# A change to a kernel

A Trainium2 kernel in Tile. Each change is traced through the code before it is run; then its result is given, and at the end why.

## The inputs

From the reference program:

~~~python
D_MODEL = 1024
BATCH = 1
SEQ = 1024
DEPTH = 2
GRID_W = 64
CTX_LEN = 256
N_MIXERS = 3
EPS = 1e-6
F32 = jnp.float32
M_EXPAND = 2
M_DI = M_EXPAND * D_MODEL
M_HEADDIM = 64
M_NH = M_DI // M_HEADDIM
M_NG = 8
M_HPG = M_NH // M_NG
M_NS = 128
M_CONV_W = 5
M_CHUNK = 128
M_CONV_CH = M_DI + 2 * M_NG * M_NS
M_IN = M_DI + M_CONV_CH + 2 * M_NH
A_HEADDIM = 64
A_NH = D_MODEL // A_HEADDIM
A_NKV = 4
A_REP = A_NH // A_NKV
A_W = A_NH * A_HEADDIM
A_KW = A_NKV * A_HEADDIM
A_IN = 2 * A_W + 2 * A_KW
A_QBLOCK = 128
ROPE_BASE = 10000.0
S_DI = D_MODEL
S_GROUP = 16
S_NG = S_DI // S_GROUP
S_P = 64
N_A = (DEPTH + N_MIXERS - 1) // N_MIXERS
N_B = (DEPTH + N_MIXERS - 2) // N_MIXERS
N_C = DEPTH // N_MIXERS
kernel_name = 'hybrid_ssd_gqa_s5_diffusion_trunk'
~~~

The reference program's inputs, by name, type and shape:

~~~text
x: float32 [1, 1024, 1024]
c: float32 [1, 1024]
ctx: float32 [1, 256, 1024]
c_ctx: float32 [1024]
norm_w: float32 [2, 1024]
mod_w: float32 [2, 1024, 3072]
mod_b: float32 [2, 3072]
final_norm_w: float32 [1024]
m_in_w: float32 [1, 1024, 6208]
m_conv_w: float32 [1, 5, 4096]
m_conv_b: float32 [1, 4096]
m_a_log: float32 [1, 2, 32]
m_dt_bias: float32 [1, 2, 32]
m_d: float32 [1, 32]
m_norm_w: float32 [1, 2048]
m_out_w: float32 [1, 2048, 1024]
a_in_w: float32 [1, 1024, 2560]
a_q_norm: float32 [1, 64]
a_k_norm: float32 [1, 64]
a_out_w: float32 [1, 1024, 1024]
s_in_w: float32 [0, 1024, 2048]
s_lambda_re: float32 [0, 2, 64, 64]
s_lambda_im: float32 [0, 2, 64, 64]
s_log_step: float32 [0, 2, 64]
s_b_re: float32 [0, 2, 64, 64, 16]
s_b_im: float32 [0, 2, 64, 64, 16]
s_c_re: float32 [0, 2, 64, 16, 64]
s_c_im: float32 [0, 2, 64, 16, 64]
s_d: float32 [0, 1024]
s_glu_w: float32 [0, 1024, 1024]
s_glu_b: float32 [0, 1024]
s_out_w: float32 [0, 1024, 1024]
~~~

## The kernel

This version passes the check below. Parts that the changes do not touch are left out, as marked.

~~~python
import heapq
from contextlib import ExitStack
from types import SimpleNamespace
import concourse.bass as bass
import concourse.tile as tile
from concourse import mybir
FT = mybir.dt.float32
FR = mybir.dt.float32r
I32 = mybir.dt.int32
AF = mybir.ActivationFunctionType
OP = mybir.AluOpType
AX = mybir.AxisListType
PSUM = bass.MemoryType.PSUM
DRAM = bass.MemoryType.DRAM
D = 1024
NT = 10
TOK = 128 * NT
KT = D // 128
EPS = 1e-6
NEVER = -1e30
# ... lines 21 to 23 left out
BLOCKS = ((0, 2), (2, 6), (6, 10))
# ... lines 25 to 28 left out
ORDER = [("c", 0, q) for q in range(4)] + [("z", 0, 0)]
for g_ in range(1, 8):
    ORDER += [("c", g_, 0), ("c", g_, 1), ("z", 0, 0)] + [("z", 0, 0)] * (g_ in (2, 4, 6)) + [("c", g_, 2), ("c", g_, 3)]
ORDER += [("z", 0, 0)] * 5
NCH, NLAB = 6, 3
URGENT, LATE, DT_RANK = 30., 40., 15.
SWITCH = {"ACT": (8., 1.28), "PE": (15., .2)}
LINK, MOVE, LAND = .5, .9, 2.6
ANY = ("tc", "wparts", "pj", "sc", "dn", "tr", "ob", "sq", "ss", "xn", "rot", "xd")
BORD = (1, 0, 9, 8, 7, 6, 5, 4, 3, 2)
ORDER3 = [("q", 0, range(2, 6)), ("gate",), ("q", 0, range(6, 10)), ("gate",), ("kv", 2, range(0, 5)), ("gate",), ("kv", 2, range(5, 10)),
          ("gate",), ("gate",), ("maxima", 0), ("gate",), ("gate",), ("gate",), ("q", 1, range(2, 6)),
          ("maxima", 1), ("gate",), ("gate",), ("gate",), ("q", 1, range(6, 10))] + [("gate",)] * 5
# ... lines 42 to 48 stand in the diff
    def count(self, ring):
        return self.turns[ring] - 1
    def turn(self, name):
        self.turns[name] = self.turns.get(name, 0) + 1
        return self.turns[name] % 2
    def op(self, eng, f, after=(), rank=0., us=.38, takes=(), uses=(), table=None, move=MOVE, small=False):
        takes = [(h, sum(x.ring == h.ring for x in takes[:i])) for i, h in enumerate(takes)]
        holds = list({id(h): h for h in (*(h for h, _ in takes), *uses)}.values())
        o = SimpleNamespace(eng=eng, f=f, after=[a for a in after if a], rank=rank, us=us, takes=takes, holds=holds,
                            table=table, end=None, n=len(self.ops), move=.05 if small else move)
        for h in holds:
            h.users += 1
        self.ops.append(o)
        return o
    def order(self):
        todo = {}
        for o in self.ops:
            todo.setdefault(o.eng, []).append(o)
        for q in todo.values():
            q.sort(key=lambda o: (o.rank, o.n))
        busy, table, moved, now, started, events = {e: 0. for e in todo}, {}, 0., 0., [], [0.]
        ends = []
        while any(todo.values()):
            now = heapq.heappop(events)
            while ends and ends[0][0] <= now + 1e-9:
                for h in heapq.heappop(ends)[2].holds:
                    h.users -= 1
                    if not h.users:
                        self.free[h.ring] += 1
            for e, q in todo.items():
                if busy[e] > now + 1e-9:
                    continue
                best = None
                for o in q:
                    if best and o.rank > best[0]:
                        break
                    if any(a.end is None or a.end + (0. if a.eng == e else LINK) > now + 1e-9 for a in o.after):
                        continue
# ... lines 87 to 93 stand in the diff
                    continue
                o = best[1]
                q.remove(o)
                for h, _ in o.takes:
                    self.free[h.ring] -= 1
# ... lines 99 to 105 stand in the diff
                    moved = max(moved, o.end) + o.move
                    o.end = moved + LAND
                started.append(o)
                heapq.heappush(ends, (o.end, o.n, o))
                for x in (busy[e], o.end, o.end + LINK):
                    heapq.heappush(events, x)
        return [o.f for o in started]
def tok0(c):
    return c * 128 + (2 if c >= 2 else 0)
def rows(ap, parts):
    return bass.AP(tensor=ap.tensor, offset=ap.offset, ap=[[0, parts]] + [list(d) for d in ap.ap])
def flat(ap):
    return ap.rearrange("p a b -> p (a b)")
def emit(tc, A, out):
    nc = tc.nc
    V, S, G, T, Q = nc.vector, nc.scalar, nc.gpsimd, nc.tensor, nc.sync
    left, right = ExitStack(), ExitStack()
    P0 = left.enter_context(tc.tile_pool(name="p0", bufs=1))
    DR = left.enter_context(tc.tile_pool(name="dr", bufs=1, space=DRAM))
    BIG = right.enter_context(tc.tile_pool(name="big", bufs=1, side="right"))
    def scratch(name, shape):
        return DR.tile(shape, FT, name=name)
    la_d = scratch("la_d", [NT, 64, 128])
# ... lines 129 to 136 left out
        T.matmul(o, lh, rh, start=first, stop=False)
        T.matmul(o, lh, rl, start=False, stop=False)
        T.matmul(o, ll, rh, start=False, stop=last)
# ... lines 140 to 151 left out
        def load(self, src, w=None):
# ... lines 153 to 157 left out
    ident = P0.tile([128, 128], FT, name="ident")
    G.affine_select(ident, ones, [[1, 128]], OP.is_equal, 0.0, base=0, channel_multiplier=-1)
# ... lines 160 to 173 left out
    def rsq(pool, ssq, width, tag, bufs=3):
# ... lines 175 to 177 left out
        G.tensor_tensor(r, r, mhalf.to_broadcast([128, n]), op=OP.pow)
        return r
    def mod_cols(i, shift, scale):
        V.tensor_copy(shcol[i], shift)
        V.scalar_tensor_tensor(gcol[i], scale, 1.0, normw[:, i, :, None].to_broadcast([128, KT, 2]),
# ... lines 183 to 185 left out
    WR = Ring(BIG, 2, 4)
    ssd, ssd_ps = ExitStack(), ExitStack()
    PS = ssd_ps.enter_context(tc.tile_pool(name="ps1", bufs=1, space=PSUM))
    PSN = {"pj": 2, "tc": 2, "st": 1, "yd": 2, "yo": 1}
    def psum(tag, shape):
        return PS.tile(shape, FT, tag=tag, bufs=PSN[tag], name=tag)
    CH = ssd.enter_context(tc.tile_pool(name="ch", bufs=NCH))
    SM = ssd.enter_context(tc.tile_pool(name="sm", bufs=1))
    u_t = SM.tile([128, 2, NT, 32], FT, name="u_t")
    te_t = SM.tile([128, 2, NT, 32], FT, name="te_t")
    dec_t = SM.tile([128, NT, 2, 32], FT, name="dec_t")
    dskip = SM.tile([128, 16], FT, name="dskip")
    dtb = SM.tile([128, 1], FT, name="dtbias")
    dtbias = dtb[64:128]
    a_bc = SM.tile([128, 64], FT, name="a_bc")
    UB = ssd.enter_context(tc.tile_pool(name="ub", bufs=1))
    ub = [UB.tile([128, UW], FT, name=f"ub{i}") for i in range(2)]
    for b in ub:
        G.memset(b[:, 0:2], 0.0)
# ... lines 205 to 211 stand in the diff
            if begun:
                begun.pop().close()
            st = ExitStack()
            begun.append(st)
            pool["now"] = st.enter_context(tc.tile_pool(name=name, bufs=1, **kw))
        return swap
    first = [plan.op("-", change("su"), us=0.)]
    X = {}
    def small(rank, dst, src):
        return plan.op("SP", lambda: Q.dma_start(dst, src), [], rank, small=True)
    def sums():
        hold = [plan.hold(n) for n in ("st", "yo", "yd")]
        t, last = {}, None
        bias = P0.tile([128, 2, 16], FT, name="modbc")
        b = small(-990, bias, A["mod_bc"])
        for i in range(32):
            ch, kt = divmod(i, KT)
            hp = plan.hold("piece")
            def bring(i=i, ch=ch, kt=kt):
                if i == 0:
                    X["spare"] = BIG.tile([128, KT * TOK], FT, tag="inh", name="spare")
                w = X["spare"][:, (i % 20) * 512:(i % 20 + 1) * 512]
                Q.dma_start(w, A["mod_w"][0, kt * 128:(kt + 1) * 128, ch * 512:(ch + 1) * 512])
            def product(i=i, ch=ch, kt=kt):
                if i == 0:
                    t["p"] = [psum(n, [128, 4, 2]) for n in ("st", "yo", "yd", "yd")]
# ... lines 238 to 251 left out
    def normalised(t, rank):
        hold, x = plan.hold("ch" if t < NCH else "xt"), {}
        js = plan.hold("junk")
        def bring():
            x["t"] = CH.tile([128, CW], FT, tag="ch", name="xt")[:, 0:D] if t < NCH else \
                pool["now"].tile([128, D], FT, tag="xt", bufs=4, name="xt")
            Q.dma_start(x["t"], A["ctx"][t * 128:(t + 1) * 128, :] if t < 2 else A["x"][(t - 2) * 128:(t - 1) * 128, :])
        def square():
            x["s"] = pool["now"].tile([128, 1], FT, tag="ssq", bufs=4, name="ssq")
            S.activation(pool["now"].tile([128, D], FT, tag="junk", bufs=1, name="junk"), x["t"], AF.Square, accum_out=x["s"])
# ... lines 262 to 267 left out
        a = plan.op("POOL", lambda: G.tensor_tensor(x["r"], x["r"], mhalf, op=OP.pow), [a], rank, .55)
        a = plan.op("DVE", lambda: V.tensor_scalar(x["t"], x["t"], x["r"], None, op0=OP.mult), [a], rank, 1.0, uses=[hold])
        return x, hold, a
    def modulated(b, xs, cols, rank):
        lo, hi = NBLK[b]
        n, j = hi - lo, int(lo == 0)
        for kt in range(KT):
            bank, raw, t = plan.hold("tc"), plan.hold("raw"), {}
            def turn(kt=kt, t=t):
                t["p"] = psum("tc", [128, 512])
                for i, x in enumerate(xs):
                    T.transpose(t["p"][:, i * 128:(i + 1) * 128], x[0]["t"][:, kt * 128:(kt + 1) * 128], ident)
# ... lines 280 to 307 left out
    second = [plan.op("-", change("su2", reuse_waits="tile"), list(ready_in.values()), us=0.)]
# ... lines 309 to 315 left out
        Y[name] = pool["now"].tile(shape, FT, name=name)
        return Y[name]
    def step_sizes():
        raw, parts = plan.hold("wraw"), [plan.hold("wparts") for _ in range(2)]
        t = {}
        def bring():
            t["w"] = WR.raw_tile()
            Q.dma_start(t["w"], A["w_dt"])
# ... lines 324 to 331 left out
        ws = []
# ... lines 333 to 335 left out
        done = []
        for b, (lo, hi) in enumerate(NBLK):
            bank, p, last = plan.hold("pj"), {}, None
            w5 = hi - lo > 256
            for kt in range(KT):
                def product(kt=kt, p=p, lo=lo, hi=hi):
# ... lines 342 to 351 left out
            def bias(b=b, p=p, lo=lo, hi=hi):
# ... lines 353 to 360 left out
    def decays(a):
        cs = []
        for c0, c1 in ((0, 8), (8, 10)):
            bank, t = plan.hold("tc"), {}
            def turn(c0=c0, c1=c1, t=t):
                t["p"] = psum("tc", [128, 8, 2, 32])
                for c in range(c0, c1):
                    T.transpose(flat(t["p"][:, c - c0]), Y["dv"][:, c * 128:(c + 1) * 128], ident[0:64, 0:64])
# ... lines 369 to 436 left out
        a = step("DVE", lambda: V.tensor_tensor(te_t, te_t, Y["lnd"], op=OP.add), te + [ln], .82)
        te = step("ACT", lambda: S.activation(te_t, te_t, AF.Exp), [a], .76, table="exp")
        u = step("DVE", lambda: V.tensor_tensor(u_t, Y["lnd"], Y["la"], op=OP.subtract), las + [ln], .82)
        lac = step("DVE", lambda: V.tensor_copy(tab("lac", [128, NT, 2, 32]).rearrange("p c d h -> p d c h"), Y["la"]), las, .5)
        ls, es = [], []
        for c0, c1 in ((0, 4), (4, 8), (8, 10)):
            bank, t = plan.hold("tc"), {}
            def turn(c0=c0, c1=c1, t=t):
                t["p"] = psum("tc", [64, 4, 128])
                for c in range(c0, c1):
                    T.transpose(t["p"][:, c - c0, :], Y["lac"][:, c].rearrange("p d h -> p (d h)"), ident)
# ... lines 448 to 451 left out
            def expo(c0=c0, c1=c1, t=t):
                if not c0:
                    tab("eT", [64, NT, 128])
                S.activation(Y["eT"][:, c0:c1], t["p"][:, :c1 - c0], AF.Exp)
# ... lines 456 to 461 left out
    te_op, u_op, la_op, e_op, dec_ops = decays(step_sizes())
    third = [plan.op("-", change("sp", reuse_waits="tile"), [la_op, e_op, te_op, u_op] + dec_ops, us=0.)]
    def load(src, after=(), rank=0., raws="wraw"):
        raw, parts, t = plan.hold(raws), plan.hold("wparts"), {}
        odd = plan.turn("wlo")
        def bring():
            t["w"] = WR.raw_tile()
            Q.dma_start(t["w"], src)
        def high():
            t["hi"] = BIG.tile([128, 512], FR, tag="whi", bufs=4, name="whi")
            t["lo"] = BIG.tile([128, 512], FR, tag="wlo", bufs=4, name="wlo")
            S.activation(t["hi"], t["w"], AF.Copy)
        def low():
            (G if odd else V).tensor_tensor(t["lo"], t["w"], t["hi"].bitcast(FT), op=OP.subtract)
        a = plan.op("SP", bring, after, rank - 40, takes=[raw])
        a = plan.op("ACT", high, [a], rank - 30, .627, takes=[parts], uses=[raw])
        a = plan.op(*(("POOL", low, [a], rank - 30, 1.44) if odd else ("DVE", low, [a], rank - 30, .80)),
                    uses=[raw, parts])
        return t, parts, a
    def project(ct, rank):
        w = [load(A["w_in"][ct, :, h * 512:(h + 1) * 512], rank=rank + .1 * h) for h in range(2)]
        for b, (lo, hi) in enumerate(NBLK):
            bank, t, last = plan.hold("pj"), {}, None
            def product(kt, t=t, lo=lo, hi=hi):
                if kt == 0:
                    t["p"] = psum("pj", [128, 512])[:, :hi - lo]
                k = slice((kt % 4) * 128, (kt % 4 + 1) * 128)
                ws = w[kt // 4][0]
                mm3(t["p"], ws["hi"][:, k], ws["lo"][:, k], X["inh"][:, kt, lo:hi], X["inl"][:, kt, lo:hi], kt == 0,
# ... lines 491 to 497 stand in the diff
        i, evs = plan.count("ub"), []
        for lo, hi, pt, bank, mm in project(16 + ct, rank):
            def evict(lo=lo, hi=hi, pt=pt):
                o = 2 if lo == 0 else 4
                S.activation(ub[i % 2][:, lo + o:hi + o], pt["p"], AF.Copy)
            evs.append(plan.op("ACT", evict, [mm] + evs[:1], rank - 1e4, .585 if hi - lo > 256 else .375,
                               takes=[u] if lo == 0 else [], uses=[u, bank]))
        def first():
            t["a"] = CH.tile([128, CW], FT, tag="ch", name="acc")
            S.activation(t["a"], ub[i % 2][:, 0:CW], AF.Copy, scale=convw[:, ct, 0:1])
        def tap(k):
            V.scalar_tensor_tensor(t["a"], ub[i % 2][:, k:k + CW], convw[:, ct, k:k + 1], t["a"], op0=OP.mult, op1=OP.add)
        a = plan.op("ACT", first, evs + [rest[0]], rank - URGENT, 1.364, takes=[out], uses=[u])
        for k in range(1, 5):
            a = plan.op("DVE", lambda k=k: tap(k), [a], rank - URGENT, 1.70, uses=[u, out])
        a = plan.op("ACT", lambda: S.activation(t["a"], t["a"], AF.Silu, bias=convb[:, ct:ct + 1]), [a, rest[1]], rank - URGENT, 1.367,
                    uses=[out], table="silu")
        return t, out, a
    def z_tile(zt, rank):
        for lo, hi, pt, bank, mm in project(zt, rank):
# ... lines 518 to 521 left out
            a = plan.op("ACT", gate, [mm], rank - 1e4, .594 if hi - lo > 256 else .382, takes=[hold], uses=[bank], table="silu")
            plan.op("SP", lambda lo=lo, hi=hi, t=t: (S if zt > 13 else Q).dma_start(z_d[zt, :, lo:hi], t["z"]), [a], rank, uses=[hold])
    def mix(g, chs, rank):
        (x0, hx0, ax0), (x1, hx1, ax1), (bt, hb, ab), (ct, hc, ac) = chs
        xs, hx = (x0, x1), (hx0, hx1)
        h4 = slice(4 * g, 4 * g + 4)
        seq = [0.]
        def op(eng, f, after, us, **kw):
            seq[0] += .01
            return plan.op(eng, f, after, rank + seq[0], us, **kw)
        s = {}
# ... lines 533 to 571 stand in the diff
                    S.activation(s["PV"][:, 0], t["st"], AF.Copy)
                pv[0] = op("ACT", keep, mms, .604, takes=[hPV], uses=[bank, hPV])
            else:
                ht = plan.hold("tm")
                def decay():
                    t["tm"] = pool["now"].tile([128, 2, 4, 64], FT, tag="tm", bufs=1, name="tm")
                    G.tensor_tensor(t["tm"], s["PV"][:, i - 1], dec_t[:, i, :, h4][:, :, :, None].to_broadcast([128, 2, 4, 64]),
                                    op=OP.mult)
# ... lines 580 to 635 stand in the diff
            n, t0 = (c1 - c0) * 128, tok0(c0)
            bk["x"] = []
            for q in range(2):
                def add(q=q):
                    x = xs[q]["a"][:, t0:t0 + n]
                    V.scalar_tensor_tensor(x, x, dskip[:, 2 * g + q:2 * g + q + 1], bk["yd"][q][:, :n], op0=OP.mult, op1=OP.add)
                bk["x"].append(op("DVE", add, bk["ops"] + [r[0] for r in ready.values()] + [r[1] for r in ready.values()],
                                  .85 if n > 256 else .55, uses=[bk["h"], hx[q]]))
        def y_out(bi, q):
            bk = blocks[bi]
            c0, c1 = bk["c"]
            n, t0, k0, prev = (c1 - c0) * 128, tok0(c0), c0 * 128, None
            t = {}
            for d in range(2):
                he, hy = plan.hold("es"), plan.hold("yo")
                cs = [(c, c if d == 0 else STEP_B[c]) for c in range(c0, c1)]
                cs = [(c, i) for c, i in cs if i]
                lo, hi = (cs[0][0] - c0) * 128, (cs[-1][0] + 1 - c0) * 128
                def bring(d=d):
                    t["e", d] = pool["now"].tile([128, 512], FT, tag="es", bufs=3, name="es")
                    for j in range(2):
                        src = bass.AP(tensor=e_d.tensor, offset=e_d.offset + (d * 32 + 4 * g + 2 * q + j) * TOK + c0 * 128,
                                      ap=[[0, 64], [1, n]])
                        Q.dma_start(t["e", d][j * 64:(j + 1) * 64, :n], src)
                def outer(d=d, cs=cs):
                    t["y"] = psum("yo", [128, 512])
                    for c, i in cs:
                        T.matmul(t["y"][:, (c - c0) * 128:(c - c0 + 1) * 128], flat(s["PV"][:, i - 1, d, 2 * q:2 * q + 2, :]),
                                 ct["a"][:, tok0(c):tok0(c) + 128], start=True, stop=True)
# ... lines 665 to 671 stand in the diff
                if bi == 0:
                    eng, E, us = "DVE", V, .30
                def add(d=d, E=E, lo=lo, hi=hi):
                    o = t["e", d][:, lo:hi]
                    E.tensor_tensor(o, o, xs[q]["a"][:, t0 + lo:t0 + hi] if bi == 0 or d == 0 else t["e", 0], op=OP.add)
                a = op(eng, add, [a, bk["x"][q]] if prev is None or bi == 0 else [a, prev[0]], us,
                       uses=[he, hx[q]] + ([prev[1]] if prev and bi else []))
                prev = (a, he)
                if bi == 0 or d == 1:
# ... lines 681 to 696 stand in the diff
        for bi in (1, 2):
            for q in range(2):
                y_out(bi, q)
    LATER = [(0, 4), (0, 5)] + [(1, i) for i in range(6)]
    macc = [UB.tile([128, 512], FT, name=f"macc{j}") for j in range(2)]
    done = [None]
    def mod_later(n, q, rank):
        i, ch = LATER[n]
        both = range(1 + (n < 6))
        for kt in (2 * q, 2 * q + 1):
            raw, t = plan.hold("mraw"), {}
            def bring(kt=kt, t=t):
                t["w"] = pool["now"].tile([128, 512], FT, tag="mraw", bufs=2, name="mraw")
                Q.dma_start(t["w"], A["mod_w"][i, kt * 128:(kt + 1) * 128, ch * 512:(ch + 1) * 512])
# ... lines 711 to 715 left out
            a = plan.op("SP", bring, third, rank - 20, takes=[raw])
            for j in both:
                done[0] = plan.op("DVE", lambda j=j, f=add: f(j), [a, done[0]], rank, .92, uses=[raw])
# ... lines 719 to 721 left out
        def bias():
            t["r"] = pool["now"].tile([128, 512], FT, tag="mraw", bufs=2, name="mr")
# ... lines 724 to 726 left out
        for j in both:
# ... lines 728 to 731 left out
            def high(j=j, w=w):
                w["hi"] = BIG.tile([128, 512], FR, tag="whi", bufs=4, name="whi")
                w["lo"] = BIG.tile([128, 512], FR, tag="wlo", bufs=4, name="wlo")
                S.activation(w["hi"], macc[j], AF.Copy)
            def low(j=j, w=w):
                V.tensor_tensor(w["lo"], macc[j], w["hi"].bitcast(FT), op=OP.subtract)
            def total(w=w):
                w["p"] = psum("tc", [128, 512])
                T.matmul(w["p"], onesr, w["hi"], start=True, stop=False)
                T.matmul(w["p"], onesr, w["lo"], start=False, stop=True)
            def keep(k=k, w=w):
                S.activation(t["r"][k:k + 1], w["p"][k:k + 1], AF.Copy)
            def store(j=j, k=k):
                Q.dma_start(m_d[j:j + 1, n * 512:(n + 1) * 512], t["r"][k:k + 1])
            a = plan.op("DVE", plus, [b, done[0]], rank, .70, uses=[hr])
            a = plan.op("ACT", high, [a], rank, .627, takes=[hp])
            a = plan.op("DVE", low, [a], rank, .80, uses=[hp])
            last.append(a)
            a = plan.op("PE", total, [a], rank, .47, takes=[bank], uses=[hp])
            a = plan.op("ACT", keep, [a], rank, .59, uses=[bank, hr])
            plan.op("SP", store, [a], rank, uses=[hr])
        done[0] = last[-1]
    chs, rank, zts = {}, 0., iter(range(16))
    for kind, g, q in ORDER:
        rank += 10
        if kind == "z":
            z_tile(next(zts), rank)
            continue
        chs.setdefault(g, []).append(conv_tile((2 * g, 2 * g + 1, 16 + g, 24 + g)[q], rank))
# ... lines 761 to 766 stand in the diff
    begun.pop().close()
    ssd.close()
    ssd_ps.close()
    p2, p2_ps = ExitStack(), ExitStack()
    PS = p2_ps.enter_context(tc.tile_pool(name="ps2", bufs=1, space=PSUM, reuse_waits="tile"))
    M2 = p2.enter_context(tc.tile_pool(name="m2", bufs=1, reuse_waits="tile"))
    work = [M2.tile([128, 5, 1024], FT, tag=n, name=f"work{n}") for n in ("kh", "kl")]
    work.append(M2.tile([128, 3, 1024], FT, tag="vv", name="workvv"))
    def psum(tag, shape):
        return PS.tile(shape, FT, tag=tag, bufs={"ob": 6, "tr": 2}[tag], name=tag)
    with ExitStack() as st:
        S2 = st.enter_context(tc.tile_pool(name="s2", bufs=1, reuse_waits="tile"))
# ... lines 779 to 783 left out
        rings = {n + str(i): 1 for n, k in (("y", 3), ("yh", 3), ("raw", 6), ("h1", 5), ("x2", 2), ("w", 2)) for i in range(k)}
        plan = Plan({**rings, "wa": 4, "wb": 4, "wraw": 2, "ob": 6, "tr": 2, "graw": 2, "wg": 4, "sq": 2, "ss": 4, "xn": 3, "rot": 2, "xd": 4,
# ... lines 786 to 788 left out
        def context_rows():
            a = [plan.op("SP", lambda i=i: Q.dma_start(rt1[2 * i:2 * i + 2], m_d[:, (i + 1) * 1024:(i + 2) * 1024]), [], 125, small=True)
                 for i in range(2)]
            gs = [plan.op("SP", lambda j=j: Q.dma_start(gts[j], rows(m_d[j, 0:1024], 128)), [], 126, move=1.75) for j in range(2)]
            hold, t = plan.hold("tr"), {}
            def turn():
                t["p"] = psum("tr", [128, KT, 4])
                for kt in range(KT):
                    T.transpose(t["p"][:, kt, :], rt1[:, kt * 128:(kt + 1) * 128], ident[0:4, 0:4])
# ... lines 798 to 800 left out
        def weights(b, kt, h, R):
            n = (b * 16 + kt) * 2 + h
            ring, own = ("wb", R2) if kt % 2 and n > 3 else ("wa", WR)
            raw, parts, t = plan.hold(f"raw{n % 6}" if n > 1 else "wraw"), plan.hold(ring), {}
            def bring():
                t["w"] = raw6[n % 6] if n > 1 else WR.raw_tile()
                Q.dma_start(t["w"], A["m_out_w"][kt * 128:(kt + 1) * 128, h * 512:(h + 1) * 512])
            def high():
                t["hi"] = own.pool.tile([128, 512], FR, tag="whi", bufs=4, name="whi")
                t["lo"] = own.pool.tile([128, 512], FR, tag="wlo", bufs=4, name="wlo")
                S.activation(t["hi"], t["w"], AF.Copy)
            def low(E):
                E.tensor_tensor(t["lo"], t["w"], t["hi"].bitcast(FT), op=OP.subtract)
# ... lines 814 to 818 left out
        def gated(b, kt, R):
# ... lines 820 to 822 left out
            hy, hh, t = plan.hold(f"y{k}"), plan.hold(f"yh{k}"), {}
            acc = work[1][:, 3, (b == 1) * 512:((b == 1) + 1) * 512][:, :n]
            def bring():
                for n_, d in (("yt", y_d), ("zt", z_d)):
                    t[n_] = S2.tile([128, 512], FT, tag=f"{n_}{k}", bufs=1, name=n_)[:, :n]
                    Q.dma_start(t[n_], d[kt, :, b0 * 128:b1 * 128])
# ... lines 829 to 838 left out
            a = plan.op("POOL", lambda: G.tensor_tensor(t["yt"], t["yt"], t["zt"], op=OP.mult), [a], R - 40, 1.47 if wide else 1.27, uses=[hy])
# ... lines 840 to 849 left out
        def products(b):
# ... lines 851 to 853 left out
            for kt in range(16):
                R = 1000 * b + 20 * kt
                y, hh, ly = gated(b, kt, R)
                ws = [weights(b, kt, h, R) for h in range(2)]
                for t in range(b0, b1):
                    def product(t=t, kt=kt, y=y, ws=ws):
# ... lines 860 to 879 left out
                c = plan.op("POOL", lambda h1=h1, g=g: G.tensor_tensor(h1[:, 512:], h1[:, 512:], g[:, 512:], op=OP.mult), [c] + rows_in, R - 700,
                            1.46, uses=[hold])
# ... lines 882 to 903 left out
        def closing(b):
# ... lines 905 to 919 left out
            root = plan.op("POOL", lambda: G.tensor_tensor(t["r"], t["r"], mhalf.to_broadcast([128, n]), op=OP.pow), [a], R - 400, 1.2)
            for i in range(b0, b1):
                R = 1000 * (b + 1) + 60 * (i - b0)
                h1, hold, done = Z["h1", i]
                hx, x = plan.hold(f"x2{i % 2}"), {}
                xt = work[1][:, i % 2]
                def bring(i=i, xt=xt):
                    Q.dma_start(xt, A["ctx"][i * 128:(i + 1) * 128, :] if i < 2 else A["x"][(i - 2) * 128:(i - 1) * 128, :])
# ... lines 928 to 941 left out
                a = plan.op("POOL", lambda x=x: G.tensor_tensor(x["r"], x["r"], mhalf, op=OP.pow), [a], R - 60, .65)
                a = plan.op("ACT", lambda x=x, xt=xt, h1=h1: S.activation(xt, h1, AF.Copy, scale=x["r"]), [a], R, 1.05, uses=[hx, hold])
                for h in range(2):
                    bank, hw, p = plan.hold("tr"), plan.hold(f"w{h}"), {}
                    def turn(i=i, h=h, xt=xt, p=p):
                        p["p"] = turn_half(i, xt, h)
# ... lines 948 to 963 left out
        def other_pool():
            st.close()
            S3 = L["s3"] = st.enter_context(tc.tile_pool(name="s3", bufs=1, reuse_waits="tile"))
# ... lines 967 to 981 left out
        scaled = plan.op("DVE", lambda: V.tensor_scalar(L["qkn"][:, 0], L["qkn"][:, 0], 0.125, None, op0=OP.mult), [a], HEAD + 10, .1)
# ... lines 983 to 994 left out
        def split(ring, own, src, R, wide_low):
            raw, parts, t = plan.hold({"wa": "wraw", "wg": "graw"}[ring]), plan.hold(ring), {}
            def bring():
                t["w"] = own().tile([128, 512], FT, tag="wraw", bufs=2, name="wraw")
                Q.dma_start(t["w"], src)
            def high():
                t["hi"] = own().tile([128, 512], FR, tag="whi", bufs=4, name="whi")
                t["lo"] = own().tile([128, 512], FR, tag="wlo", bufs=4, name="wlo")
                S.activation(t["hi"], t["w"], AF.Copy)
            def low(E):
                E.tensor_tensor(t["lo"], t["w"], t["hi"].bitcast(FT), op=OP.subtract)
# ... lines 1006 to 1012 left out
        def group(j, tiles, R, finish):
            banks, po, last = {t: plan.hold("ob") for t in tiles}, {}, {}
            for kt in range(KT):
                r = R + 14 * kt
                w, parts, got = split("wa", lambda: BIG, A["wqkv"][j, :, kt * 512:(kt + 1) * 512], r, kt % 2 == 1)
                for i, t in enumerate(tiles):
                    def product(t=t, kt=kt, w=w):
# ... lines 1020 to 1045 left out
                x["xd"] = tile4("xd", 4)
                w = L["qkn"][:, which] if t < 2 else L["tabs"][which][:, t - 2, 0]
                V.tensor_tensor(x["xd"], x["xn"], w[:, None, :].to_broadcast([128, 4, 64]), op=OP.mult)
# ... lines 1049 to 1057 left out
            a = plan.op("POOL", lambda: G.tensor_tensor(x["r"], x["r"], mhalf.to_broadcast([128, 4]), op=OP.pow), [a], R - 40, 1.1, uses=[hss])
# ... lines 1059 to 1063 left out
                a = plan.op("DVE", lambda: V.tensor_tensor(x["xd"], x["xd"], x["rot"], op=OP.add), [a, b], R, .43, uses=[hd, hr])
# ... lines 1065 to 1081 left out
            a = plan.op("DVE", lambda: V.tensor_tensor(x["qs"][:, 1], x["pt"], x["qs"][:, 0].bitcast(FT), op=OP.subtract), [a], R, .43,
                        uses=[bank, hold])
            stored.setdefault((j, t), []).append(plan.op("SP", store, [a], R, us=1.5, uses=[hold], move=1.))
        def put_k(t, x, made, bank, R):
            k = slice(t * 128, (t + 1) * 128)
            def parts(i):
# ... lines 1088 to 1113 left out
        def gate(m, b, R):
# ... lines 1115 to 1119 left out
            def product(q):
# ... lines 1121 to 1129 left out
            a = plan.op("ACT", lambda: S.activation(L["sg"][:, place], t["p"], AF.Silu), [a, cleared], R + 30, .6, takes=[hold], uses=[bank],
                        table="silu")
# ... lines 1132 to 1170 left out
        emptied = plan.op("POOL", empty_tiles, [], HEAD + 300, 1.3)
# ... lines 1172 to 1193 left out
            def turn():
                t["p"] = psum("tr", [64, 128])
                T.transpose(t["p"], t["m"][1], ident)
# ... lines 1197 to 1199 left out
        turns = [(m, b) for m in range(8) for b in range(2)]
# ... lines 1201 to 1220 left out
    with ExitStack() as st:
        PS = st.enter_context(tc.tile_pool(name="ps4", bufs=1, space=PSUM, reuse_waits="tile"))
        S4 = st.enter_context(tc.tile_pool(name="s4", bufs=1, reuse_waits="tile"))
        def psum(tag, shape):
            return PS.tile(shape, FT, tag=tag, bufs={"sc": 3, "ot": 1, "dn": 1}[tag], name=tag)
        def pair():
            return psum("sc", [128, 2, 512])
        NP, NU = 6, len(units)
        plan = Plan({"q": 3, "sc": 3, "ot": 1, "dn": 1, "P": NP, "accP": 1, "accV": 1, "mx": 2, "rb": 2, "sg": 2, "ob": 2, "wr": 4})
        qs3.append([S4.tile([128, 512], FR, name=f"q2{i}") for i in range(3)])
        at = [S4.tile([128, 8, 512], FT, name=f"at{i}") for i in range(2)]
# ... lines 1232 to 1234 left out
        held, shifts, brought, finished, last_scores, turns = {}, {}, {}, {}, [], []
# ... lines 1236 to 1264 left out
            def turn():
                t["p"] = psum("dn", [128, 512])[0:64, 0:128]
                T.transpose(t["p"], t["m"][1], ident)
# ... lines 1268 to 1282 left out
                E, (k0, e0, h0), (kt, e1, h1), two = G if e == "POOL" else V, tiles[0], tiles[-1], len(tiles) == 2
# ... lines 1284 to 1304 left out
                    def expo(kt=kt):
                        t["P", kt] = p_tile()
                        S.activation(t["P", kt], flat(t["s", kt]), AF.Exp)
# ... lines 1308 to 1323 left out
            a = plan.op("DVE", lambda: V.tensor_tensor(t["DVE"], t["DVE"], t["POOL"], op=OP.add), [t["aPOOL"], t["aDVE"]], R + 110, 1.3,
                        uses=list(ha.values()))
# ... lines 1326 to 1339 left out
            a = plan.op("POOL", lambda: G.tensor_tensor(t["r"], t["r"], t["g"], op=OP.mult), [a, g], R + 90, 1.4, uses=[hb, hg])
            finished[u] = plan.op("DVE", lambda: V.tensor_tensor(at[b][:, p], t["b"], t["r"], op=OP.mult), [a, ev], R + 90, .66,
                                  uses=[hb, he])
# ... lines 1343 to 1348 left out
        turns.sort(key=lambda x: x[:2])
# ... lines 1350 to 1356 left out
        for kt in range(KT):
# ... lines 1358 to 1361 left out
                def bring(kt=kt, c=c, t=t):
                    t["w"] = WO.tile([128, 512], FT, tag="wr", bufs=4, name="wr")
                    Q.dma_start(t["w"], A["a_out_w"][kt * 128:(kt + 1) * 128, c])
# ... lines 1365 to 1375 left out
            def bring():
                tabs[i] = S4.tile([128, 1024], FT, tag="acc" + ("POOL", "DVE")[i], bufs=1, name="tab")
                Q.dma_start(tabs[i], rows(src, 128))
# ... lines 1379 to 1406 left out
            def bring():
                for h in range(2):
                    x["1", h] = S4.tile([128, 512], FT, tag="sg", bufs=2, name="h1")
                    Q.dma_start(x["1", h], h1_d[t, :, h * 512:(h + 1) * 512])
# ... lines 1411 to 1427 left out
            a = plan.op("DVE", lambda: V.tensor_tensor(x["s"][:, 0:1], x["s"][:, 0:1], x["s"][:, 1:2], op=OP.add), sq, R, .3)
# ... lines 1429 to 1432 left out
            a = plan.op("POOL", lambda: G.tensor_tensor(x["r"], x["r"], mhalf, op=OP.pow), [a], R, .5)
            for h in range(2):
                c2 = slice(h * 512, (h + 1) * 512)
                e = plan.op("DVE", lambda h=h, c2=c2: V.scalar_tensor_tensor(x["o", h], x["o", h], x["r"], tabs[1][:, c2], op0=OP.mult,
                                                                            op1=OP.mult), [a, in_tabs[1]], R, .66, uses=[ho[h]])
# ... lines 1438 to 1481 left out
def kernel(**inputs):
# ... lines 1483 to 1487 left out
    for name, a in layout(inputs).items():
        arrays["in_" + name] = a
        A[name] = nc.dram_tensor("in_" + name, a.shape, mybir.dt.from_np(a.dtype), kind="ExternalInput").ap()
# ... lines 1491 to 1495 left out
~~~

## The check

Each version is built for the chip and then run in the instruction-level simulator with its race detector on. The run must end, and the outputs must be finite and agree with the reference within bounds. A version can fail by a data race, a semaphore race, a deadlock, NaN or inf, wrong values, a read of memory that it has not written, or a refusal by the build. The simulator fills memory that was never written with NaN and refuses most reads of bytes that still belong to an earlier tile. Tile gives a tile its slot at its first write; tiles of one tag take their slots in the order in which the code first writes them, while other ready work may be reordered; a deadlock over slots is found when the kernel is built.

## Change 1, to the kernel above

~~~diff
--- before.py
+++ after.py
@@ -42,7 +42,7 @@
 STEP_B = {c: i for i, c in enumerate(BORD)}
 class Plan:
     def __init__(self, rings):
-        self.free, self.ops, self.turns, self.given = dict(rings), [], {}, {}
+        self.free, self.ops, self.turns, self.given, self.switch = dict(rings), [], {}, {}, dict(SWITCH)
     def hold(self, ring):
         self.turns[ring] = self.turns.get(ring, 0) + 1
         return SimpleNamespace(ring=ring, users=0, n=self.turns[ring])
@@ -87,7 +87,7 @@
                     if any(self.free[h.ring] <= i or h.ring not in ANY and h.n != self.given.get(h.ring, 0) + i + 1
                            for h, i in o.takes):
                         continue
-                    r = o.rank + (SWITCH[e][0] if o.table and o.table != table.get(e) else 0.)
+                    r = o.rank + (self.switch[e][0] if o.table and o.table != table.get(e) else 0.)
                     if best is None or r < best[0]:
                         best = (r, o)
                 if not best:
@@ -99,7 +99,7 @@
                     self.given[h.ring] = h.n
                 us = o.us
                 if o.table and o.table != table.get(e):
-                    table[e], us = o.table, us + SWITCH[e][1]
+                    table[e], us = o.table, us + self.switch[e][1]
                 busy[e] = now + us
                 o.end = busy[e]
                 if e == "SP":
@@ -205,7 +205,7 @@
         G.memset(b[:, 258:260], 0.0)
         G.memset(b[:, UW - 2:UW], 0.0)
     plan = Plan({"piece": 20, "xt": 4, "raw": 4, "wraw": 2, "mraw": 2, "wparts": 4, "pj": 2, "ub": 2, "ch": NCH, "zs": 2, "tc": 2,
-                 "st": 1, "yd": 1, "yo": 1, "xst": 1, "Bt": 1, "PV": 1, "xw": 3, "tm": 1, "lab": NLAB, "W0": 2, "W1": 2, "es": 3})
+                 "st": 1, "yd": 1, "yo": 1, "xst": 1, "Bt": 1, "PV": 1, "xw": 3, "tm": 1, "lab": NLAB, "W0": 1, "W1": 1, "es": 3})
     pool, begun = {}, []
     def change(name, **kw):
         def swap():
@@ -491,7 +491,7 @@
                     kt == KT - 1)
             for kt in range(KT):
                 last = plan.op("PE", lambda kt=kt, f=product: f(kt), [last, w[kt // 4][2], ready_in[b, kt]], rank + .01 * b,
-                               .69 if hi - lo > 256 else .36, takes=[bank] if kt == 0 else [], uses=[bank, w[kt // 4][1]])
+                               .69 if hi - lo > 256 else .36, takes=[bank] if kt == 0 else [], uses=[bank, w[kt // 4][1]], table="parts")
             yield lo, hi, t, bank, last
     def conv_tile(ct, rank):
         u, out, t = plan.hold("ub"), plan.hold("ch"), {}
@@ -533,39 +533,54 @@
         hxst, hBt, hPV = plan.hold("xst"), plan.hold("Bt"), plan.hold("PV")
         ready, blocks = {}, {}
         order = (0, 1, 9, 2, 8, 3, 7, 4, 6, 5)
-        def trans(n, c):
-            t0, bank, t = tok0(c), plan.hold("tc"), {}
-            def turn():
-                if n == 0:
-                    s["xst"] = pool["now"].tile([128, NT, 4, 64], FT, tag="xst", name="xst")
-                    s["Bt"] = pool["now"].tile([128, NT, 128], FT, tag="Bt", name="Bt")
-                t["p"] = psum("tc", [128, 3, 128])
-                for j, x in enumerate((x0, x1, bt)):
-                    T.transpose(t["p"][:, j, :], x["a"][:, t0:t0 + 128], ident)
+        at = {c: n for n, c in enumerate(order)}
+        def begin():
+            if "xst" not in s:
+                s["xst"] = pool["now"].tile([128, NT, 4, 64], FT, tag="xst", name="xst")
+                s["Bt"] = pool["now"].tile([128, NT, 128], FT, tag="Bt", name="Bt")
+        def trans(n):
+            t = {}
+            def turn(key, tiles, cs):
+                begin()
+                t[key] = psum("tc", [128, len(cs), len(tiles), 128])
+                for i, c in enumerate(cs):
+                    for j, x in enumerate(tiles):
+                        T.transpose(t[key][:, i, j, :], x["a"][:, tok0(c):tok0(c) + 128], ident)
+            cs, bank = order[2 * n:2 * n + 2], plan.hold("tc")
+            p = op("PE", lambda: turn("x", (x0, x1), cs), [ax0, ax1] + third, .45, takes=[bank] + ([] if n else [hxst]),
+                   uses=[hx0, hx1, hxst], table="whole")
             def xcopy():
-                xd = s["xst"][:, c].rearrange("p h d -> p (h d)")
+                o, i = s["xst"][:, 2 * n:2 * n + 2].rearrange("p c h d -> p (c h d)"), t["x"].rearrange("p c x t -> p (c x t)")
                 if n % 2 == 0:
-                    S.activation(xd, flat(t["p"][:, 0:2]), AF.Copy)
+                    S.activation(o, i, AF.Copy)
                 else:
-                    V.tensor_copy(xd, flat(t["p"][:, 0:2]))
-            a = op("PE", turn, [ax0, ax1, ab] + third, .33, takes=[bank] + ([hxst, hBt] if n == 0 else []), uses=[hx0, hx1, hb, hxst, hBt])
-            b = op("DVE" if n % 2 else "ACT", xcopy, [a], .42 if n % 2 else .38, uses=[bank, hxst])
-            d = op("ACT", lambda: S.activation(s["Bt"][:, c, :], t["p"][:, 2, :], AF.Copy), [a], .275, uses=[bank, hBt])
-            ready[c] = (b, d)
-        pv, held = [None], []
+                    V.tensor_copy(o, i)
+            xo = op("DVE" if n % 2 else "ACT", xcopy, [p], .68 if n % 2 else .6, uses=[bank, hxst])
+            if n % 2 == 0:
+                cb, bank2 = order[2 * n:2 * n + 4], plan.hold("tc")
+                p = op("PE", lambda: turn("b", (bt,), cb), [ab] + third, .11 * len(cb), takes=[bank2] + ([] if n else [hBt]),
+                       uses=[hb, hBt], table="whole")
+                d = op("ACT", lambda: S.activation(flat(s["Bt"][:, 2 * n:2 * n + len(cb)]), t["b"].rearrange("p c x t -> p (c x t)"),
+                                                   AF.Copy), [p], .15 * len(cb), uses=[bank2, hBt])
+                for c in cb:
+                    ready[c] = [None, d]
+            for c in cs:
+                ready[c][0] = xo
+        pv = [None]
         def state(i):
             bank, t, mms = plan.hold("st"), {}, []
             for d, c in ((0, i), (1, BORD[i])):
                 hw = plan.hold("xw")
                 def scale(d=d, c=c):
                     t[d] = pool["now"].tile([128, 4, 64], FT, tag="xw", bufs=3, name="xw")
-                    G.tensor_tensor(t[d], s["xst"][:, c], te_t[:, d, c, h4][:, :, None].to_broadcast([128, 4, 64]), op=OP.mult)
+                    G.tensor_tensor(t[d], s["xst"][:, at[c]], te_t[:, d, c, h4][:, :, None].to_broadcast([128, 4, 64]), op=OP.mult)
                 def product(d=d, c=c):
                     if d == 0:
                         t["st"] = psum("st", [128, 2, 4, 64])
-                    T.matmul(flat(t["st"][:, d]), s["Bt"][:, c, :], flat(t[d]), start=True, stop=True)
+                    T.matmul(flat(t["st"][:, d]), s["Bt"][:, at[c], :], flat(t[d]), start=True, stop=True)
                 a = op("POOL", scale, [ready[c][0], te_op], .80, takes=[hw], uses=[hxst])
-                mms.append(op("PE", product, [a, ready[c][1]] + mms, .44, takes=[bank] if d == 0 else [], uses=[bank, hw, hBt]))
+                mms.append(op("PE", product, [a, ready[c][1]] + mms, .44, takes=[bank] if d == 0 else [], uses=[bank, hw, hBt],
+                              table="whole"))
             if i == 0:
                 def keep():
                     s["PV"] = pool["now"].tile([128, 9, 2, 4, 64], FT, tag="PV", name="PV")
@@ -580,56 +595,59 @@
                 a = op("POOL", decay, [pv[0]] + dec_ops, 1.11, takes=[ht], uses=[hPV])
                 pv[0] = op("DVE", lambda: V.tensor_tensor(s["PV"][:, i], t["tm"], t["st"], op=OP.add), [a] + mms, .68,
                            uses=[ht, hPV, bank])
-        def wmat(c):
-            t0, t, ws, bank = tok0(c), {}, [], plan.hold("tc")
-            for d in range(2):
-                hl, hw = plan.hold("lab"), plan.hold(f"W{d}")
-                sgn = 1 - 2 * d
-                def bring(d=d):
-                    t["l", d] = pool["now"].tile([128, 4, 128], FT, tag="lab", bufs=NLAB, name="lab")
-                    src = bass.AP(tensor=la_d.tensor, offset=la_d.offset + (c * 64 + d * 32 + g * 4) * 128,
-                                  ap=[[0, 128], [1, 512]])
-                    Q.dma_start(flat(t["l", d]), src)
-                def close(d=d, sgn=sgn):
-                    G.affine_select(t["l", d], t["l", d], [[0, 4], [sgn, 128]], OP.is_ge, NEVER, base=0,
-                                    channel_multiplier=-sgn)
-                def expo(h, d=d):
-                    if h == 0:
-                        t["w", d] = pool["now"].tile([128, 4, 128], FT, tag=f"W{d}", bufs=2, name="W")
-                    S.activation(t["w", d][:, h], t["l", d][:, h], AF.Exp, bias=u_t[:, d, c, 4 * g + h:4 * g + h + 1])
-                a = op("SP", bring, third + [la_op], .38, takes=[hl])
-                a = op("POOL", close, [a], .88, uses=[hl])
-                for h in range(4):
-                    a = op("ACT", lambda h=h, f=expo: f(h), [a, u_op], .312, takes=[hw] if h == 0 else [], uses=[hl, hw], table="exp")
-                ws.append((hw, a))
+        def wmat(c0):
+            t, bank, hw = {}, plan.hold("tc"), [plan.hold(f"W{d}") for d in range(2)]
+            done, two = [], (c0, c0 + 1)
+            for d in (1, 0):
+                first = None
+                for k, c in enumerate(two):
+                    hl = plan.hold("lab")
+                    sgn = 1 - 2 * d
+                    def bring(d=d, k=k, c=c):
+                        t["l", d, k] = pool["now"].tile([128, 4, 128], FT, tag="lab", bufs=NLAB, name="lab")
+                        src = bass.AP(tensor=la_d.tensor, offset=la_d.offset + (c * 64 + d * 32 + g * 4) * 128,
+                                      ap=[[0, 128], [1, 512]])
+                        Q.dma_start(flat(t["l", d, k]), src)
+                    def close(d=d, k=k, sgn=sgn):
+                        G.affine_select(t["l", d, k], t["l", d, k], [[0, 4], [sgn, 128]], OP.is_ge, NEVER, base=0,
+                                        channel_multiplier=-sgn)
+                    def expo(h, d=d, k=k, c=c):
+                        if k == 0 and h == 0:
+                            t["w", d] = pool["now"].tile([128, 2, 4, 128], FT, tag=f"W{d}", bufs=1, name="W")
+                        S.activation(t["w", d][:, k, h], t["l", d, k][:, h], AF.Exp, bias=u_t[:, d, c, 4 * g + h:4 * g + h + 1])
+                    a = op("SP", bring, third + [la_op], .38, takes=[hl])
+                    a = op("POOL", close, [a], .88, uses=[hl])
+                    for h in range(4):
+                        a = op("ACT", lambda h=h, f=expo: f(h), [a, u_op, first], .312, takes=[hw[d]] if h == k == 0 else [], uses=[hl, hw[d]],
+                               table="exp")
+                    first = a
+                    done.append(a)
             def cross():
-                t["cb"] = psum("tc", [128, 128])
-                T.matmul(t["cb"], bt["a"][:, t0:t0 + 128], ct["a"][:, t0:t0 + 128], start=True, stop=True)
-            b = op("PE", cross, [ab, ac], .22, takes=[bank], uses=[hb, hc])
-            a = op("DVE", lambda: V.tensor_tensor(t["w", 0], t["w", 0], t["w", 1], op=OP.add), [w[1] for w in ws], .75,
-                   uses=[w[0] for w in ws])
-            a = op("DVE", lambda: V.tensor_tensor(t["w", 0], t["w", 0], t["cb"][:, None, :].to_broadcast([128, 4, 128]),
-                                                  op=OP.mult), [a, b], .68, uses=[ws[0][0], bank])
-            bi = [i for i, (c0, c1) in enumerate(BLOCKS) if c0 <= c < c1][0]
-            held.append((c, t, a, ws[0][0]))
-            if c % 2 == 0:
-                return
-            new, two = bi not in blocks, held[:]
-            held.clear()
+                t["cb"] = psum("tc", [128, 2, 128])
+                for k, c in enumerate(two):
+                    T.matmul(t["cb"][:, k], bt["a"][:, tok0(c):tok0(c) + 128], ct["a"][:, tok0(c):tok0(c) + 128], start=True, stop=True)
+            def weigh():
+                w = t["w", 0]
+                V.tensor_tensor(w, w, t["cb"][:, :, None, :].to_broadcast([128, 2, 4, 128]), op=OP.mult)
+            a = op("DVE", lambda: V.tensor_tensor(t["w", 0], t["w", 0], t["w", 1], op=OP.add), done, 1.3, uses=hw)
+            b = op("PE", cross, [ab, ac, done[2]], .44, takes=[bank], uses=[hb, hc], table="whole")
+            a = op("DVE", weigh, [a, b], 1.22, uses=[hw[0], bank])
+            bi = [i for i, (lo, hi) in enumerate(BLOCKS) if lo <= c0 < hi][0]
+            new = bi not in blocks
             if new:
                 blocks[bi] = {"h": plan.hold("yd"), "ops": [], "c": BLOCKS[bi]}
             bk = blocks[bi]
             def diag():
                 if new:
                     bk["yd"] = [psum("yd", [128, 512]) for q in range(2)]
-                for c, t, _, _ in two:
+                for n, c in enumerate(two):
                     k = (c - bk["c"][0]) * 128
                     for h in range(4):
                         q, j = divmod(h, 2)
-                        T.matmul(bk["yd"][q][j * 64:(j + 1) * 64, k:k + 128], s["xst"][:, c, h, :], t["w", 0][:, h, :], start=True,
-                                 stop=True)
-            bk["ops"].append(op("PE", diag, [x for c, _, w, _ in two for x in (w, ready[c][0])], 1.08, takes=[bk["h"]] if new else [],
-                                uses=[bk["h"], hxst] + [x[3] for x in two]))
+                        T.matmul(bk["yd"][q][j * 64:(j + 1) * 64, k:k + 128], s["xst"][:, at[c], h, :], t["w", 0][:, n, h, :],
+                                 start=True, stop=True)
+            bk["ops"].append(op("PE", diag, [a] + [ready[c][0] for c in two], 1.08, takes=[bk["h"]] if new else [],
+                                uses=[bk["h"], hxst, hw[0]], table="whole"))
         def inner(bi):
             bk = blocks[bi]
             c0, c1 = bk["c"]
@@ -665,7 +683,7 @@
                 def weigh(d=d, lo=lo, hi=hi):
                     V.tensor_tensor(t["e", d][:, lo:hi], t["y"][:, lo:hi], t["e", d][:, lo:hi], op=OP.mult)
                 e = op("SP", bring, third + [e_op], .8, takes=[he])
-                a = op("PE", outer, [pv[0], ac], .23 * len(cs), takes=[hy], uses=[hPV, hc])
+                a = op("PE", outer, [pv[0], ac], .23 * len(cs), takes=[hy], uses=[hPV, hc], table="whole")
                 a = op("DVE", weigh, [a, e], .68 if n > 256 else .28, uses=[he, hy])
                 last = g == NG - 1 and bi == 2
                 eng, E, us = ("DVE", V, .75) if last else ("POOL", G, 1.5)
@@ -681,16 +699,16 @@
                     def store(d=d, lo=lo, hi=hi):
                         (S if last else Q).dma_start(y_d[2 * g + q, :, k0 + lo:k0 + hi], t["e", d][:, lo:hi])
                     op("SP", store, [a], .38, uses=[he])
-        for n, c in enumerate(order):
-            trans(n, c)
+        for n in range(NT // 2):
+            trans(n)
         for i in range(9):
             state(i)
-            wmat(i)
+            if i % 2 == 0:
+                wmat(i)
             if i == 1:
                 inner(0)
             if i == 5:
                 inner(1)
-        wmat(9)
         for q in range(2):
             y_out(0, q)
         inner(2)
@@ -761,6 +779,7 @@
         mod_later(g, q, rank + LATE)
         if q == 3:
             mix(g, chs[g], rank + 1)
+    plan.switch["PE"] = (4., .08)
     with tc.manual_schedule():
         for f in plan.order():
             f()
~~~

### Trace

1. Hunks in order.
 - `Plan.__init__` adds `self.switch`, a copy of `SWITCH`.
 - `order()` reads `self.switch[e]` twice.
 - Rings `W0` and `W1` go from 2 to 1.
 - `project` products gain `table="parts"`.
 - `mix` gets a map `at`, a `begin()`, and `trans(n)` per pair of chunks. These touch PSUM tag `tc` and SBUF tags `xst` and `Bt`.
 - `state` indexes through `at[c]`, and its products gain `table="whole"`.
 - `wmat(c0)` handles two chunks with tiles `[128, 2, 4, 128]`, `bufs=1`. It touches `lab`, `W0`, `W1`, `tc` and `yd`.
 - `outer` gains a table. The call loops run `trans` five times and `wmat` at even i.
 - `plan.switch["PE"] = (4., .08)` precedes `plan.order()`.

2. Scheduler tables. `table.get(e)` is None for PE at first, so the first labelled op pays .08. Labels appear only on ACT and PE ops, and both are keys of `SWITCH`. The copy is per plan, so later plans keep (15, .2). No KeyError arises, and estimated times affect only the issue order.

3. `trans`, pairs. `order = (0,1,9,2,8,3,7,4,6,5)`. n=0 takes (0,1) into `xst[:, 0:2]`, n=2 takes (8,3) into 4:6, and n=4 takes (6,5) into 8:10. `at` gives 0→0, 1→1, 9→2, 2→3, 8→4, 3→5, 7→6, 4→7, 6→8, 5→9, which are the same positions. The PSUM tile `[128, 2, 2, 128]` is 512 fp32, exactly one 2 KiB bank. Inside a chunk the order is x0's 128 channels then x1's, which is four heads of 64, so `p (c x t)` matches `p (c h d)`.

4. `trans`, B part. It runs at n=0, 2, 4. `order[0:4]` goes to Bt 0:4, `order[4:8]` to 4:8, and `order[8:12]` is two entries, to 8:10. PSUM is `[128, 4, 1, 128]`, again one bank, and 256 columns at n=4. Is any `ready[c][0]` still None when read? For n=0 `cb` = 0,1,9,2; chunks 9 and 2 get theirs at n=1. All five `trans` calls precede `state(0)`, so every entry is complete.

5. Closures. `cs`, `cb`, `bank` and `t` are locals of one `trans` call. `t["x"]` and `t["b"]` are distinct keys, each written by its own turn before its copy. `p` is reused only as a plan handle. The later `at = [S4.tile...]` in `emit` is another scope's name, since `mix` assigns its own.

6. `begin()` creates both tiles from whichever turn runs first, while the B turn at n=0 takes `hBt` and the x turn takes `hxst`. Can the handle for `Bt` be made while the previous group's states still read theirs? Yes, but the slot comes with the first write, which is the ACT copy after the op that took `hBt`. This holds where the n=0 turns run first.

7. Can a later x turn run before n=0's? Only n=0 has `hxst` in `takes`; n=1 takes a `tc` bank, and `tc` is in `ANY`. If group g-1 still holds `xst`, n=1 of g is eligible and n=0 is not. The old turns had the same shape but waited on `ab`. With `NCH` = 6, group g's B tile needs a `ch` slot freed by g-1, whose four tiles plus g's x0 and x1 fill the ring. The first one freed is normally bt, after its last cross, and the B convolution then costs about 1.36 + 4·1.70 + 1.37 = 9.5 us, by which time the last diag is over. The new x turns wait only on `[ax0, ax1] + third`, so that protection is gone for x.

8. How close is it? Take g=2, with mix(1) at rank 101. After the last products of c(1,3), PE has two projections, each 8·(.69 + .69 + .36) ≈ 14 us if two blocks exceed 256 columns. With mix work interleaved and 10 us of convolution, ax1(2) comes at about 45 us or later. The remaining users of `xst` are the scales and diags of g-1. From ac at about 10 us, five wmats of 16 exps (5 us of ACT), 2.5 us of DVE and 1.1 us of PE for the diag each end around 45 to 50 us, the first partly prepared earlier. The trans ops of g=2 have rank 161 and up, behind z at 130 and 140 and the products of c(2,2) and c(2,3). PE would take one early only when nothing of lower rank, with the 4 that `plan.switch["PE"]` adds for a change of table counted in, is ready and a `tc` bank is free. If that happened, the new `xst` would be written in program order before old readers, a slot cycle at build. The printed lines leave this possible but do not establish it.

9. B turns. They still wait for `ab`, so the slot argument of step 7 keeps `hBt` free by then. A B turn before an x turn is covered by `begin()`.

10. `wmat` by hand, c0=0. The order is d=1 k=0, d=1 k=1, d=0 k=0, d=0 k=1. `lab` holds are numbered in that order and taken in it, with 3 slots for 4 holds; each is freed after its four exps. `W1` is taken by h==k==0 of d=1, where `expo` also calls `tile()`; k=1 waits on `first`, so `t["w", d]` exists. `f=expo` and the defaults d, k, c bind early. `W0` behaves the same way.

11. Could one slot of `W0` or `W1` deadlock? `W1` is freed after the add of the previous wmat, and `W0` after its diag. That diag needs `[a]`, `ready[c][0]` and possibly `yd`. `yd` is freed by `inner`'s adds, which need only diags of the same block and the trans copies. `cross` takes `tc` after `done[2]`, then `weigh` frees it with no further `tc` need. No cycle. Bytes: 2 tags × 2 × 2 KiB before, 2 × 1 × 4 KiB now, so equal.

12. Operands. `weigh` reads w from SBUF and `cb` from PSUM, one PSUM tensor input, as the Trainium skill on PSUM requires for VectorE. `cb[:, :, None, :]` has free dims 2, 4, 128 with step 0 in the middle. That is three free dims, within the three-dimensional tensor_tensor layout of the skill's page on DVE operands. Cross writes 2·128 fp32 in one bank at disjoint columns with `start=True, stop=True`. Nothing accumulates afterwards, so cleared bits harm nothing.

13. Diag. It reads `t["w", 0][:, n, h, :]` with n from `enumerate(two)`, matching k of the exps, and `xst[:, at[c]]`. Column k is (c - c0 of block)·128: for c0=4, block (2,6), k = 256 and 384. `new` is true at c0 = 0, 2, 6. `inner(0)` comes after wmat(0), `inner(1)` at i=5 after wmat(2) and wmat(4), and `inner(2)` after wmat(8). Dropping `wmat(9)` loses nothing.

14. In-place add in `inner` overwrites x0 and x1. It waits on all `r[0]` and `r[1]`, which follow the PE transposes through their copies. The read-before-write order is kept.

15. State. `scale` reads `xst[:, at[c]]` after `ready[c][0]`; `product` reads `Bt[:, at[c]]` after `ready[c][1]`. `te_t` and `dec_t` stay indexed by real chunk or step. Consistent.

16. Weighing. Values, shapes, space and holds all close. The riskiest new access is the first write of `xst` by an x turn freed from `ab`. It is held back only by `takes=[bank] + ([] if n else [hxst])` at n=0 and by the much later ranks of the other turns. The forecast is a pass, with a slot deadlock as the main remaining way to fail.

Verdict before the run: it passes the check (chance of passing: 73 in 100).

### Result

The version deadlocked.

~~~text
DeadlockException: Deadlock detected!
Tile xst_2143 (needed by I-2206, InstTensorCopy from kernel.py::557) is waiting for a slot of tag 'xst' (without tag= or offset=, a tile's tag is its name) of pool 'sp' (bufs=1); all of that tag's slots are held by xst_1329.
Tile tc_2214 (needed by I-2215, InstMatmult from kernel.py::758) is waiting for a slot of tag 'tc' (without tag= or offset=, a tile's tag is its name) of pool 'ps1' (bufs=2); all of that tag's slots are held by tc_2145, tc_2190.
Tile es_2243 (needed by I-2244, InstDMACopy from kernel.py::677) is waiting for a slot of tag 'es' (without tag= or offset=, a tile's tag is its name) of pool 'sp' (bufs=3); all of that tag's slots are held by es_2088, es_2130, es_2210.
If the tiles on a line above must be live at the same time, raise bufs= for their tag or give some of them another tag.
  line 1511, in kernel: with tile.TileContext(nc, schedule_with_timeline_sim=True) as tc:
~~~

## Trying a fix

Step 7 found it: `xst_2143`, first written by the odd-n `V.tensor_copy` at line 557, wants the slot `xst_1329` still holds; the `tc` and `es` waits follow. Later x turns need n=0's turn in `after`; later B turns carry the same slip with `hBt`.

~~~diff
--- before.py
+++ after.py
@@ -534,5 +534,5 @@
         ready, blocks = {}, {}
         order = (0, 1, 9, 2, 8, 3, 7, 4, 6, 5)
-        at = {c: n for n, c in enumerate(order)}
+        at, lead = {c: n for n, c in enumerate(order)}, {}
         def begin():
             if "xst" not in s:
@@ -548,6 +548,7 @@
                         T.transpose(t[key][:, i, j, :], x["a"][:, tok0(c):tok0(c) + 128], ident)
             cs, bank = order[2 * n:2 * n + 2], plan.hold("tc")
-            p = op("PE", lambda: turn("x", (x0, x1), cs), [ax0, ax1] + third, .45, takes=[bank] + ([] if n else [hxst]),
+            p = op("PE", lambda: turn("x", (x0, x1), cs), [ax0, ax1, lead.get("x")] + third, .45, takes=[bank] + ([] if n else [hxst]),
                    uses=[hx0, hx1, hxst], table="whole")
+            lead.setdefault("x", p)
             def xcopy():
                 o, i = s["xst"][:, 2 * n:2 * n + 2].rearrange("p c h d -> p (c h d)"), t["x"].rearrange("p c x t -> p (c x t)")
@@ -559,6 +560,7 @@
             if n % 2 == 0:
                 cb, bank2 = order[2 * n:2 * n + 4], plan.hold("tc")
-                p = op("PE", lambda: turn("b", (bt,), cb), [ab] + third, .11 * len(cb), takes=[bank2] + ([] if n else [hBt]),
+                p = op("PE", lambda: turn("b", (bt,), cb), [ab, lead.get("b")] + third, .11 * len(cb), takes=[bank2] + ([] if n else [hBt]),
                        uses=[hb, hBt], table="whole")
+                lead.setdefault("b", p)
                 d = op("ACT", lambda: S.activation(flat(s["Bt"][:, 2 * n:2 * n + len(cb)]), t["b"].rearrange("p c x t -> p (c x t)"),
                                                    AF.Copy), [p], .15 * len(cb), uses=[bank2, hBt])
~~~

Every later turn of a kind now follows the n=0 turn, which cannot start until `hxst` or `hBt` is free, so all readers of the old tile precede its successor in program order. The first turn depends on no other turn, and `after` drops None, so no cycle appears. No tile or byte is added. The issue order shifts, and a second ordering fault hidden by this deadlock is the main risk; the `W0`, `W1` and `yd` chains recount without a cycle. Chance of passing: 87 in 100.

The patched version passed the check.

The run confirms that this deadlock is gone in the check; the patched version was not run on a chip. The patch cures the ordering with one dependence per later turn. It gives up only issuing a later turn before n=0's of its kind, and keeps the pairing. The B edit was not tested alone. The printed code shows no further place: `yd`'s first diag precedes its sibling through the single `W0` slot.

## Why change 1 failed

The deciding rule comes from the code and the message: a slot goes out at the first write, in code order, so, with every engine's order fixed by `manual_schedule`, an op that can make that write must not come ahead of users of the old tile that need work queued behind it; here it is enough that it comes after the op that took the ring. Before the change every turn, x0 and x1 included, also waited on `ab`, which kept them all late together.

On a chip. The build stops while the instructions are being ordered, so no program exists and nothing reaches a chip.

The trace in hindsight. Step 7 found the hole: n=1 is eligible while n=0 is not. Step 8 then let estimated times and ranks decide, although rank orders only ops that are ready together. The printed code shows how lower-ranked work can dry up. The products of c(g,2) and c(g,3) can all be issued, and the PE work of group g-1 then waits for ACT, DVE and Pool, while `ax0` and `ax1` are already done. No dependence forces n=0 first.

Step 16 repeats the error. It limits `takes=[bank] + ([] if n else [hxst])` to n=0 correctly, but for n=1 to 4, which that expression exempts, it counts "the much later ranks of the other turns" as holding the write back.

Step 9 is also weak. `begin()` only guarantees that the name exists, and B turns at n=2 and 4 take no `hBt`. The patched version closes that second gap with `lead.get("b")`.

The starting kernel had the same `takes` shape, so the wait on `ab` was protection by schedule, not by a dependence on the op that took the ring.

To carry over. When one op takes a tile's ring and sibling ops can also make the tile's first write, check that each sibling is forced to follow the taker, by a dependence in `after` or through another ring, as `W0` does for `yd`. Estimated times and ranks do not replace it, least of all when a change drops a wait the siblings shared.
